# A change to a kernel

A Trainium2 kernel in raw Bass. Each change is traced through the code before it is run; then its result is given, and at the end why.

## The inputs

From the reference program:

~~~python
D_MODEL = 2048
BATCH = 1
SEQ = 256
DEPTH = 1
MIX_WIDTH = D_MODEL
GDN_WIDTH = MIX_WIDTH // 2
GDN_HEAD_DIM = 128
GDN_HEADS = GDN_WIDTH // GDN_HEAD_DIM
GDN_CHUNK = 64
CONV_WIDTH = 4
RG_WIDTH = MIX_WIDTH - GDN_WIDTH
RG_BLOCKS = 8
RG_BLOCK_DIM = RG_WIDTH // RG_BLOCKS
LRU_C = 8.0
N_GROUPS = 4
EXPERTS_PER_GROUP = 8
N_EXPERTS = N_GROUPS * EXPERTS_PER_GROUP
TOP_K = 2
EXPERT_FF = D_MODEL // 4
NORM_EPS = 1e-6
IN_COLS = 4 * GDN_WIDTH + 2 * GDN_HEADS + 2 * RG_WIDTH
kernel_name = "hymba_gdn_rglru_hmoe_block"
~~~

The reference program's inputs, by name, type and shape:

~~~text
x: float32 [1, 256, 2048]
norm_mix_w: float32 [1, 2048]
w_in: float32 [1, 2048, 6160]
gdn_conv_w: float32 [1, 4, 3072]
gdn_a_log: float32 [1, 8]
gdn_dt_bias: float32 [1, 8]
gdn_norm_w: float32 [1, 128]
rg_conv_w: float32 [1, 4, 1024]
rg_conv_b: float32 [1, 1024]
rg_w_rgate: float32 [1, 8, 128, 128]
rg_b_rgate: float32 [1, 1024]
rg_w_igate: float32 [1, 8, 128, 128]
rg_b_igate: float32 [1, 1024]
rg_lambda: float32 [1, 1024]
rg_norm_w: float32 [1, 1024]
w_out: float32 [1, 2048, 2048]
norm_ffn_w: float32 [1, 2048]
router_w_group: float32 [1, 2048, 4]
router_b_group: float32 [1, 4]
router_w_expert: float32 [1, 2048, 32]
router_b_expert: float32 [1, 32]
expert_w1: float32 [1, 32, 2048, 512]
expert_w3: float32 [1, 32, 2048, 512]
expert_w2: float32 [1, 32, 512, 2048]
norm_final_w: float32 [2048]
~~~

## The kernel

This version passes the check below. Parts that the changes do not touch are left out, as marked.

~~~python
from contextlib import ExitStack
import numpy as np
import concourse.bass as bass
from concourse import mybir
F32 = mybir.dt.float32
F32R = mybir.dt.float32r
I32 = mybir.dt.int32
BF16 = mybir.dt.bfloat16
U32 = mybir.dt.uint32
ALU = mybir.AluOpType
ACT = mybir.ActivationFunctionType
AX = mybir.AxisListType
P = 128
D = 2048
T = 256
NT = T // P
KD = D // P
NH = 8
HD = 128
TAPS = 4
GW = NH * HD
NG = 4
EG = 8
NE = NG * EG
FF = 512
FC = FF // P
SLOTS = 64
PIECE = 2048
RING = 3
COMB = (6, 7, 0, 1)
WOUT = [(n, c) for n in range(4) for c in (0, 2)] + [(n, c) for n in range(4) for c in (1, 3)]
LEVELS = 7
EPS = 1e-6
# ... lines 34 to 36 left out
HD2 = D // 2
# ... lines 38 to 42 left out
C_ID = 0
C_BIG = C_ID + P
C_LV = C_BIG + P
C_TRI = C_LV + LEVELS * P
C_ONE = C_TRI + P
C_IO = C_ONE + P
C_GRP = C_IO + SLOTS + 1
C_SEL = C_GRP + NE
C_END = C_SEL + 16
# ... lines 52 to 56 left out
Q_LAM = 19
Q_RGN = 20
Q_NG = 21
Q_OFF = 23
Q_BETA = 24
NQ = 26
def constants():
    c = np.zeros((P, C_END), np.float32)
    j, i = np.meshgrid(np.arange(P), np.arange(P), indexing="ij")
# ... lines 66 to 69 left out
        c[:, C_LV + l * P:C_LV + (l + 1) * P] = (j // (2 * b) == i // (2 * b)) & (j // b % 2 == 0) & (i // b % 2 == 1)
    c[:, C_TRI:C_TRI + P] = j < i
# ... lines 72 to 78 stand in the diff
        self.eng, self.sem, self.base, self.n = eng, sem, 0, 0
    def __call__(self, ins):
# ... lines 81 to 98 left out
def build(nc, ins, out, slots=SLOTS):
    (x, norm_mix_w, w_in, gdn_conv_w, gdn_a_log, gdn_dt_bias, gdn_norm_w, rg_conv_w, rg_conv_b, rg_w_rgate,
     rg_b_rgate, rg_w_igate, rg_b_igate, rg_lambda, rg_norm_w, w_out, norm_ffn_w, router_w_group,
     router_b_group, router_w_expert, router_b_expert, expert_w1, expert_w3, expert_w2, norm_final_w, const) = ins
    with ExitStack() as ctx:
        def sb(name, shape, dt=F32):
            return ctx.enter_context(nc.sbuf_tensor(name, shape, dt))
        def sem(name):
            return ctx.enter_context(nc.semaphore(name))
        bank = [ctx.enter_context(nc.psum_tensor(f"bank{i}", [P, 512], F32)) for i in range(8)]
        with ExitStack() as rounded:
            def sbr(name, shape):
                return rounded.enter_context(nc.sbuf_tensor(name, shape, F32R))
            parts = sbr("act_parts", [P, 2, KD, T])
            wparts = sbr("w_parts", [P, RING, 2, PIECE])
            sbr("ew5_r", [P, 4096])
            fw_r = sbr("fw_r", [P, 6 * 2048])
# ... lines 116 to 122 left out
        hT = sb("hT", [P, KD, T])
        mixT = sb("mixT", [P, KD, T])
        cst = sb("cst", [P, C_END])
# ... lines 126 to 130 left out
            def take(self, *dims):
                n = int(np.prod(dims))
                a = self.ap[:, self.at:self.at + n]
                self.at += n
                assert self.at <= self.size, (self.at, self.size)
                if len(dims) == 1:
                    return a
                names = "abcd"[:len(dims)]
                return a.rearrange(f"p ({' '.join(names)}) -> p {' '.join(names)}", **dict(zip(names, dims)))
        raw = fw[:, 0:RING * PIECE].rearrange("p (s n) -> p s n", s=RING)
# ... lines 141 to 170 left out
        prm = R6.take(NQ, NH)
# ... lines 172 to 174 left out
        mixw = sb("mixw", [P, KD])
        ffnw = sb("ffnw", [P, KD])
        sums = sb("sums", [P, NT, 4])
        k1 = sb("k1", [P, NT])
        wk = sb("wk", [P, NT])
        cqc = sb("cqc", [P, NT])
        rk = sb("rk", [P, NT])
        sdk = sb("sdk", [P, NT])
        oss = sb("oss", [P, NT])
        fr = sb("fr", [P, NT])
        fi = sb("fi", [P, NT])
# ... lines 186 to 204 stand in the diff
        px = fw_r[:, 6144:8192].rearrange("p (q k t) -> p q k t", q=2, k=4)
        wfin = fw[:, 0:D]
        ahead = [fw[:, 6144:8192], spare[:, :]]
        rw = cst[:, C_BIG:C_BIG + KD * 36].rearrange("p (k n) -> p k n", k=KD)
        rb = cst[:, C_BIG + KD * 36:C_BIG + KD * 36 + 36]
        R4 = Region(misc[:, D:], 640)
# ... lines 211 to 218 left out
        slot = R4.take(NT, NE + 2)
# ... lines 220 to 236 left out
        R5r = Region(parts[:, 0].rearrange("p a b -> p (a b)"), 4096)
        R5r.at = R5.at - NT * 2 * 3 * SLOTS
# ... lines 239 to 242 left out
        xT = hT[:, :, :]
        junk2 = fw[:, D:2 * D]
        junk3 = cst[:, C_BIG + KD * 36 + 36:C_BIG + KD * 36 + 548]
        ident = cst[:, C_ID:C_ID + P]
# ... lines 247 to 253 stand in the diff
        s_high = sem("s_high")
        s_restD = sem("s_restD")
        s_hH = sem("s_hH")
        s_hL = sem("s_hL")
# ... lines 258 to 264 left out
        s_init = sem("s_init")
        s_vecT = sem("s_vecT")
# ... lines 267 to 278 stand in the diff
        s_prm = sem("s_prm")
        s_proj = sem("s_proj")
# ... lines 281 to 283 left out
        s_evac = sem("s_evac")
        s_rx = sem("s_rx")
# ... lines 286 to 292 stand in the diff
        s_rgmm = sem("s_rgmm")
        s_ri = sem("s_ri")
# ... lines 295 to 317 left out
        s_r1m = sem("s_r1m")
        s_r1 = sem("s_r1")
# ... lines 320 to 326 stand in the diff
        s_yrt = sem("s_yrt")
        s_yr = sem("s_yr")
# ... lines 329 to 331 left out
        s_ph = sem("s_ph")
        s_k1 = sem("s_k1")
# ... lines 334 to 340 stand in the diff
        s_rw = sem("s_rw")
        s_hss = sem("s_hss")
# ... lines 343 to 352 left out
        s_x3 = sem("s_x3")
        s_h2l = sem("s_h2l")
# ... lines 355 to 361 stand in the diff
        s_gex = sem("s_gex")
        s_route = sem("s_route")
# ... lines 364 to 373 left out
        s_placeT = sem("s_placeT")
        s_comb = sem("s_comb")
# ... lines 376 to 382 stand in the diff
        s_g = sem("s_g")
        s_Y = sem("s_Y")
# ... lines 385 to 391 left out
        w_in_v = w_in[0].rearrange("(k p) n -> p k n", p=P)
        BLOCK_COL = [0, GW, 2 * GW, 3 * GW, 4 * GW + 2 * NH, 5 * GW + 2 * NH]
        x_v = x[0].rearrange("(t p) d -> p t d", p=P)
        w_out_v = w_out[0].rearrange("(k p) n -> p k n", p=P)
        out_v = out[0].rearrange("(t p) d -> p t d", p=P)
# ... lines 397 to 420 stand in the diff
                sp.dma_start(raw[:, b % RING].rearrange("p (k n) -> p k n", k=KD),
                             w_in_v[:, :, bass.ds(h * P + BLOCK_COL[b], P)]).then_inc(s_win[b % RING], 16)
            def load_rg(h):
                sp.dma_start(rgw[:, 0, :], rg_w_rgate[0, h]).then_inc(s_rgw, 16)
                sp.dma_start(rgw[:, 1, :], rg_w_igate[0, h]).then_inc(s_rgw, 16)
            for b in range(6):
# ... lines 427 to 437 stand in the diff
            with sp.Fori(1, NH) as h:
                for b in range(6):
# ... lines 440 to 446 left out
            for m, (n, c) in enumerate(WOUT):
                slot_free(NH * 6 + m)
                sp.dma_start(raw[:, m % RING].rearrange("p (k n) -> p k n", k=4),
                             w_out_v[:, c * 4:c * 4 + 4, n * 512:(n + 1) * 512]).then_inc(s_win[m % RING], 16)
                if m == RING - 1:
                    sp.wait_ge(s_prm, 1)
                    sp.dma_start(x2, x_v).then_inc(s_x2r, 16)
                    sp.dma_start(ffnp[:, :], norm_ffn_w[0].rearrange("(p k) -> p k", k=KD)).then_inc(s_ffnp, 16)
                if m == 10:
# ... lines 456 to 459 left out
                    sp.dma_start(rb[:, 0:NG], router_b_group.broadcast_to([P, NG])).then_inc(s_rw, 16)
                    sp.dma_start(rb[:, NG:], router_b_expert.broadcast_to([P, NE])).then_inc(s_rw, 16)
# ... lines 462 to 473 left out
            sp.dma_start(ahead[0], expert_piece(AHEAD, 0)[:, 0:D]).then_inc(s_ahead, 16)
            sp.wait_ge(s_mix, 2 * NH)
            sp.dma_start(ahead[1], expert_piece(AHEAD, 0)[:, D:D + 1024]).then_inc(s_ahead, 16)
# ... lines 477 to 511 left out
            sp.dma_start(wfin, norm_final_w.rearrange("(a d) -> a d", a=1).broadcast_to([P, D])).then_inc(s_wfin, 16)
# ... lines 513 to 518 left out
        def _(pe):
            def mm(o, l, r, start, stop):
# ... lines 521 to 546 stand in the diff
                for b in range(6):
                    o = bank[b % 2][:, 0:T]
                    wait_piece(h * 6 + b)
                    if b >= 2 or not isinstance(h, int):
# ... lines 551 to 556 stand in the diff
                        if k == KD - 1:
                            l.then_inc(s_proj, 1)
                        yield
            def keys(h):
                pe.wait_ge(s_silu, h * 3 + 2)
                mm(bank[5][:, :], cq[:, 1, 0:P], cq[:, 0:2, :].rearrange("p b i -> p (b i)"), True, True)
                mm(bank[4][:, 0:T], cq[:, 1, P:T], cq[:, 0:2, P:T], True, True).then_inc(s_kk, 1)
# ... lines 564 to 575 left out
            def gates(h):
# ... lines 577 to 580 left out
                mm(bank[6][:, T:], rgw[:, 1, :], xc, True, True).then_inc(s_rgmm, 1)
# ... lines 582 to 586 left out
            def square_sums(h):
                pe.wait_ge(s_sqy, h + 1)
                mm(bank[6][:, 0:T], ones, sqy, True, True).then_inc(s_ssy, 1)
            def heads(h, fill, last_done, nxt):
# ... lines 591 to 621 left out
                mm(bank[5][:, 0:P], tt[:, 1, 0, :], vt[:, 0, :], True, True).then_inc(s_y0m, 1)
                fill(4)
                pe.wait_ge(s_y0, h + 1)
                mm(bank[5][:, P:2 * P], A[:, 1, 1, :], yv[:, 0, :], True, True).then_inc(s_r1m, 1)
                pe.wait_ge(s_w, h + 1)
                mm(bank[7][:, 0:P], A[:, 0, 0, :], yv[:, 0, :], True, True)
                mm(bank[7][:, P:T], A[:, 0, 1, :], yv[:, 0, :], False, False)
                fill(4)
                pe.wait_ge(s_r1, h + 1)
                mm(bank[5][:, 2 * P:3 * P], tt[:, 1, 1, :], yv[:, 1, :], True, True).then_inc(s_y1m, 1)
                fill(4)
# ... lines 633 to 648 stand in the diff
                steps = project(i)
                def fill(n):
                    for _ in range(n):
                        next(steps, None)
                heads(i - 1, fill, not first, i)
                keys(i)
                for _ in steps:
# ... lines 656 to 684 left out
            steps = early()
# ... lines 686 to 790 left out
            def gate_slots():
                for pair in range(2):
                    at = pair * 4
# ... lines 794 to 921 left out
                    combine(pe.snap(r * NQUAD + (NQUAD - 1)), 1, t)
# ... lines 923 to 944 stand in the diff
                    act.wait_ge(s_proj, g - RING + 1)
# ... lines 946 to 961 stand in the diff
                if b == 3:
                    act.activation(thz, src, ACT.Tanh, scale=0.5)
                act.activation((th[:, 0], th[:, 1], th[:, 2], zr, xr, gg)[b], src, ACT.Copy).then_inc(s_evac, 1)
            def tanh_half(h, b):
                act.wait_ge(s_conv, h * 3 + b + 1)
                act.activation(th[:, b], cq[:, b], ACT.Tanh, scale=0.5).then_inc(s_th, 1)
            def squares(h):
                act.wait_ge(s_silu, h * 3 + 2)
                act.activation(sq, cq[:, 0, :], ACT.Square).then_inc(s_sq2, 1)
# ... lines 971 to 980 left out
            def roots(h):
# ... lines 982 to 986 left out
                act.activation(sqy, bank[6][:, 0:T], ACT.Sqrt, bias=eps_c[:, 0:1]).then_inc(s_yrt, 1)
# ... lines 988 to 998 left out
            def gates(h):
                act.wait_ge(s_rgmm, h + 1)
                act.wait_ge(s_ph, h + 1)
                act.activation(lru[:, 0], bank[6][:, 0:T], ACT.Tanh, scale=0.5, bias=ph_bias(0)).then_inc(s_ri, 1)
                act.activation(lru[:, 1], bank[6][:, T:], ACT.Tanh, scale=0.5, bias=ph_bias(1)).then_inc(s_ri, 1)
            def gelu_square(h):
                act.wait_ge(s_evac, h * 6 + 6)
                act.activation(gl2, gg, ACT.Square, scale=GELU_C ** 0.5).then_inc(s_gsq, 1)
            def factors(h):
# ... lines 1008 to 1010 left out
                act.activation(lru[:, 5], lru[:, 2], ACT.Tanh).then_inc(s_a, 1)
                act.wait_ge(s_gv, h + 1)
                act.activation(gl2, gl2, ACT.Tanh, scale=GELU_S).then_inc(s_gth, 1)
            def key_norms(h):
                act.wait_ge(s_k1, h + 1)
                act.activation(sdk[:, :], k1[:, :], ACT.Sqrt).then_inc(s_sdk, 1)
                act.wait_ge(s_m2, h + 1)
                act.activation(lru[:, 4], lru[:, 5], ACT.Sqrt, scale=-1.0).then_inc(s_mu, 1)
            def y_square(h):
                act.wait_ge(s_y, h + 1)
                act.activation(sqy, yb, ACT.Square, scale=0.5 * QSCALE).then_inc(s_sqy, 1)
            def heads(h, between):
                between(0)
                for lv in range(1, LEVELS):
                    act.wait_ge(s_P, h * (LEVELS - 1) + lv)
                    act.activation(pm, bank[3][:, T:].rearrange("p (t i) -> p t i", t=NT), ACT.Copy).then_inc(s_Pc, 1)
                    between(lv)
                act.wait_ge(s_y0m, h + 1)
                act.activation(yv[:, 0, :], bank[5][:, 0:P], ACT.Copy).then_inc(s_y0, 1)
                between(LEVELS)
                act.wait_ge(s_y1m, h + 1)
                act.activation(yv[:, 2, :], bank[5][:, 2 * P:3 * P], ACT.Copy).then_inc(s_y1, 1)
# ... lines 1033 to 1044 stand in the diff
            gelu_square(0)
            gates(0)
            PER = 2
            def body(i, first):
                h = i - 1
                def between(n):
                    if n == 0:
                        high(h * 6 + 8, 2, h * 2 + 3, (0,))
                    elif n == 1:
# ... lines 1054 to 1095 left out
            act.activation(px[:, 0], mixT[:, 0:4, :], ACT.Copy).then_inc(s_mixH, 1)
# ... lines 1097 to 1144 left out
            def row_squares(n, t):
                act.activation(junk3, x2[:, t, n * 512:(n + 1) * 512], ACT.Square,
                               accum_out=sums[:, t, n:n + 1]).then_inc(s_sums, 1)
# ... lines 1148 to 1175 left out
            for t in range(NT):
                act.activation(le[:, t, 0:NG], lg[:, t, 0:NG], ACT.Exp, bias=gts[:, t, 0:1],
                               accum_out=gts[:, t, 1:2])
# ... lines 1179 to 1183 left out
            def gate_slots(n):
                act.wait_ge(s_gsm, n + 1)
                for side in range(2):
                    rows = slice(side * 64, side * 64 + SLOTS)
# ... lines 1188 to 1191 left out
            def gathered(n, banks):
                for g in (1, 3, 5, 7):
                    act.wait_ge(s_xg, n * 8 + g + 1)
                    for c in range(2):
                        l = act.activation(xT[:, 2 * g + c, :], bank[banks[g]][:, c * T:(c + 1) * T], ACT.Copy,
                                           scale=ffnp[:, 2 * g + c:2 * g + c + 1])
                    l.then_inc(s_xeA, 1)
            def quad(n, last):
                for j in range(QUAD):
# ... lines 1201 to 1204 left out
                    act.activation(hs, bank[2][:, :], ACT.Copy, scale=gs[:, j:j + 1]).then_inc(s_hs, 1)
                    act.wait_ge(s_HT, e + 1)
                    act.activation(eth, bank[3][:, :].rearrange("p (k i) -> p k i", k=FC)[:, :, 0:SLOTS],
                                   ACT.Tanh, scale=0.5).then_inc(s_eth, 1)
# ... lines 1209 to 1218 left out
                    for i in range(2):
# ... lines 1220 to 1223 left out
                        for side in range(2):
                            act.activation(y_hi[side * 64:side * 64 + 64, side ^ (j % 2), i * 512:(i + 1) * 512],
                                           bank[4 + i][side * 64:side * 64 + 64, :], ACT.Copy).then_inc(s_yeA, 1)
# ... lines 1227 to 1233 left out
            for t in range(NT):
                act.wait_ge(s_add[t], rounds * (4 * NP))
                link(act.activation(junk2, x2[:, t], ACT.Square, accum_out=stat[:, t:t + 1]))
                act.activation(stat[:, 2 + t:3 + t], stat[:, t:t + 1], ACT.Sqrt, scale=1.0 / D,
                               bias=eps_c[:, 0:1]).then_inc(s_frt, 1)
        @block.vector
        def _(dve):
            link = Link(dve, l_dve)
            V = nc.vector
            def log1p(out_, u, tmp, x2_, r_):
                link(V.tensor_scalar(tmp, u, 2.0, None, ALU.add))
                link(V.reciprocal(r_, tmp))
                link(V.tensor_tensor(tmp, u, r_, ALU.mult))
                link(V.tensor_tensor(x2_, tmp, tmp, ALU.mult))
                link(V.tensor_scalar(r_, x2_, 2.0 / 15, None, ALU.mult))
                for c in (13, 11, 9, 7, 5, 3):
# ... lines 1250 to 1309 stand in the diff
                    if s == 0:
                        if q == "rx":
                            i = V.tensor_scalar(o, src, pc[:, Q_RGC + j:Q_RGC + j + 1], pc[:, Q_CB:Q_CB + 1],
                                                ALU.mult, ALU.add)
# ... lines 1314 to 1316 left out
                    else:
                        w = pc[:, Q_RGC + j:Q_RGC + j + 1] if q == "rx" else pc[:, j * 3 + q:j * 3 + q + 1]
                        i = V.scalar_tensor_tensor(o[:, s:], src[:, 0:T - s], w, o[:, s:], ALU.mult, ALU.add)
# ... lines 1320 to 1327 left out
            def conv(h, b):
                dve.wait_ge(s_evac, h * 6 + b + 1)
                conv_taps(h, cq[:, b], th[:, b], b, s_conv)
            def silu(h, b):
                dve.wait_ge(s_th, h * 3 + b + 1)
                V.scalar_tensor_tensor(cq[:, b], th[:, b], 1.0, cq[:, b], ALU.add, ALU.mult).then_inc(s_silu, 1)
# ... lines 1334 to 1338 left out
            def head_params(h):
                V.tensor_copy(ph[:, :], prm[:, :, h]).then_inc(s_ph, 1)
                dve.wait_ge(s_ph, h + 1)
            def gates(h):
                dve.wait_ge(s_gsq, h + 1)
                V.scalar_tensor_tensor(gl2, gl2, 1.0, gg, ALU.add, ALU.mult).then_inc(s_gv, 1)
                dve.wait_ge(s_ri, h * 2 + 2)
                V.tensor_scalar(lru[:, 2], lru[:, 0], 1.0, ph[:, Q_LAM:Q_LAM + 1], ALU.add, ALU.mult).then_inc(s_la, 1)
            def factors(h):
# ... lines 1348 to 1350 left out
                V.scalar_tensor_tensor(lru[:, 5], lru[:, 4], 1.0, lru[:, 5], ALU.add, ALU.mult).then_inc(s_m2, 1)
# ... lines 1352 to 1363 left out
            def finish(h, rgn):
# ... lines 1365 to 1368 left out
                V.reciprocal(sqy, sqy).then_inc(s_yr, 1)
# ... lines 1370 to 1372 left out
            def system(h):
# ... lines 1374 to 1378 left out
                V.scalar_tensor_tensor(A[:, :, 2, :], bank[4][:, 0:T].rearrange("p (b i) -> p b i", b=2), wk[:, 1:2],
                                       Dk[:, 2:3, :].broadcast_to([P, 2, P]), ALU.mult, ALU.mult).then_inc(s_aa, 1)
# ... lines 1381 to 1384 left out
                V.tensor_tensor(tt[:, 1], idb_, atm[:, 0], ALU.subtract).then_inc(s_X, 1)
# ... lines 1386 to 1391 left out
            def query_norms(h):
                dve.wait_ge(s_ssm, h + 1)
                V.tensor_scalar(cqc[:, :], bank[4][:, T + NT:T + 2 * NT], 4.0 * HD * EPS, 16.0 * HD * EPS * EPS,
                                ALU.mult, ALU.add).then_inc(s_w, 1)
                dve.wait_ge(s_w, h + 1)
            def heads(h, between):
                LU = LEVELS - 1
                between(0)
                for lv in range(1, LEVELS):
                    dve.wait_ge(s_U, h * LU + lv)
                    u = bank[2][:, :].rearrange("p (b t i) -> p b t i", b=2, t=NT)
                    if lv < LU - 1:
                        V.tensor_tensor(tt[:, 0], tt[:, 0], u[:, 0], ALU.subtract).then_inc(s_T, 1)
# ... lines 1405 to 1407 left out
                    elif lv == LU - 1:
                        V.tensor_tensor(tt, tt, u, ALU.subtract).then_inc(s_T, 1)
                    else:
                        dve.wait_ge(s_T, h * LU + LU)
                        V.tensor_tensor(tt[:, 1], tt[:, 1], u[:, 1], ALU.subtract).then_inc(s_X, 1)
# ... lines 1413 to 1415 left out
                V.tensor_tensor(yv[:, 1, :], vt[:, 1, :], bank[5][:, P:2 * P], ALU.subtract).then_inc(s_r1, 1)
                between(LEVELS)
            def recur(h):
                link(V.scalar_tensor_tensor(lru[:, 1], lru[:, 1], 1.0, xc, ALU.add, ALU.mult))
                dve.wait_ge(s_mu, h + 1)
                link(V.scalar_tensor_tensor(lru[:, 2], lru[:, 1], 0.5, lru[:, 4], ALU.mult, ALU.mult))
# ... lines 1422 to 1445 stand in the diff
            norm_sums(0)
            head_params(0)
            system(0)
            def body(i, first):
                h = i - 1
                def between(n):
                    if n == 0:
                        gates(h)
                    elif n == 1:
# ... lines 1455 to 1493 left out
            V.tensor_tensor(px[:, 1], mixT[:, 0:4, :], px[:, 0], ALU.subtract).then_inc(s_mixL, 1)
# ... lines 1495 to 1584 left out
            at = {}
# ... lines 1586 to 1723 left out
            def quad(n, q, first, last):
                b3 = bank[3][:, :].rearrange("p (k i) -> p k i", k=FC)
                for j in range(QUAD):
# ... lines 1727 to 1747 left out
                    for i in range(2):
                        for side in range(2):
                            half = side ^ (j % 2)
                            rows, cols = slice(side * 64, side * 64 + 64), slice(i * 512, (i + 1) * 512)
# ... lines 1752 to 1775 left out
        def _(pool):
# ... lines 1777 to 1822 left out
~~~

## The check

Each version is built for the chip and then run in the instruction-level simulator with its race detector on. The run must end, and the outputs must be finite and agree with the reference within bounds. A version can fail by a data race, a semaphore race, a deadlock, NaN or inf, wrong values, a read of memory that it has not written, or a refusal by the build. The simulator fills memory that was never written with NaN and refuses most reads of bytes that still belong to an earlier tile.

## Change 1, to the kernel above

~~~diff
--- before.py
+++ after.py
@@ -72,7 +72,7 @@
     c[:, C_ONE:C_ONE + P] = 1
     c[:, C_IO:C_IO + SLOTS + 1] = np.arange(SLOTS + 1)
     c[:, C_GRP:C_GRP + NE] = np.arange(NE) // EG
-    c[:16, C_SEL:C_SEL + 16] = np.eye(16)
+    c[:32, C_SEL:C_SEL + 16] = np.concatenate([np.eye(16)] * 2)
     return c
 class Link:
     def __init__(self, eng, sem):
@@ -186,19 +186,29 @@
         rgp = sb("rgp", [P, 1])
         eps_c = sb("eps_c", [P, 2])
         stat = sb("stat", [P, 8])
-        rows = sb("rows", [16, 3, P])
+        rows = sb("rows", [NH, 3, P])
         gb = R1b.take(3, P)
-        rows_d = nc.dram_tensor("decay_rows", (16, 3 * P), F32, kind="Internal").ap()
+        rows_d = nc.dram_tensor("decay_rows", (NH, 3 * P), F32, kind="Internal").ap()
         xn = mixT[:, :, :].rearrange("p (t k) i -> p t (k i)", t=NT)
         R0 = Region(fw[:, RING * PIECE:], 6144)
         junk = R0.take(D)
         wba = R0.take(KD, 16)
         vec = R0.take(2, P)
-        bar = R0.take(12, T)
-        tkn = R0.take(4, NT, 16)
-        lamt = R0.take(6, NH)
-        par16 = R0.take(4)
-        cmask = R0.take(T)
+        wbp_at = RING * PIECE + R0.at
+        R0.take(KD * 32)
+        wbp = fw_r[:, wbp_at:wbp_at + KD * 32].rearrange("p (k q n) -> p k q n", k=KD, q=2)
+        dg = R0.take(NT, P)
+        st = R0.take(12)
+        bas = R0.take(T)
+        zz, uu, eu, lp, lt1, lt2, sp3 = (R0.take(NT + 1, NH) for _ in range(7))
+        gk = R0.take(NT, NH)
+        bt = R0.take(NT, NH)
+        alog = R0.take(NH)
+        ealog = R0.take(NH)
+        dtb = R0.take(NH)
+        junkd = hT[:, 0:4, :].rearrange("p a b -> p (a b)")
+        below = cst[:, C_TRI:C_TRI + P]
+        sel = cst[0:32, C_SEL:C_SEL + 16]
         x2 = fw[:, 8192:12288].rearrange("p (t d) -> p t d", t=NT)
         hn_hi = [fw_r[:, D:2 * D], fw_r[:, 2 * D:3 * D]]
         hn_lo = [misc_r[:, 0:D], fw_r[:, 0:D]]
@@ -247,7 +257,15 @@
         ones = cst[:, C_ONE:C_ONE + P]
         FIRST = (0, 1, 4, 5, 6, 0, 1, 4)
         s_cst = sem("s_cst")
-        s_x = sem("s_x")
+        s_x = [sem(f"s_xin{i}") for i in range(2)]
+        s_id = sem("s_id")
+        s_xsum = sem("s_xsum")
+        s_wbH = sem("s_wbH")
+        s_wbL = sem("s_wbL")
+        s_bas = sem("s_bas")
+        s_tok = sem("s_tok")
+        s_bu = sem("s_bu")
+        s_gk = sem("s_gk")
         s_vec = sem("s_vec")
         s_wba = sem("s_wba")
         s_win = [sem(f"s_win{b}") for b in range(RING)]
@@ -267,12 +285,9 @@
         s_xss = sem("s_xss")
         s_xh = sem("s_xh")
         s_xT = sem("s_xT")
-        s_hT = sem("s_hT")
-        s_hTa = sem("s_hTa")
         s_ba = sem("s_ba")
         s_bath = sem("s_bath")
         s_barow = sem("s_barow")
-        s_lex = sem("s_lex")
         s_par = sem("s_par")
         s_alog = sem("s_alog")
         s_tokT = sem("s_tokT")
@@ -286,7 +301,6 @@
         s_gsq = sem("s_gsq")
         s_gv = sem("s_gv")
         s_gth = sem("s_gth")
-        s_gate = sem("s_gate")
         s_rows = sem("s_rows")
         s_gbm = sem("s_gbm")
         s_gb = sem("s_gb")
@@ -320,7 +334,6 @@
         s_y1m = sem("s_y1m")
         s_y1 = sem("s_y1")
         s_o = sem("s_o")
-        s_oss = sem("s_oss")
         s_sqy = sem("s_sqy")
         s_ssy = sem("s_ssy")
         s_rt = sem("s_rt")
@@ -334,7 +347,6 @@
         s_mix = sem("s_mix")
         l_dve = sem("l_dve")
         l_act = sem("l_act")
-        l_pool = sem("l_pool")
         s_x2r = sem("s_x2r")
         s_x2 = sem("s_x2")
         s_ffnp = sem("s_ffnp")
@@ -355,7 +367,6 @@
         s_turn = sem("s_turn")
         s_cnt = sem("s_cnt")
         s_tri = sem("s_tri")
-        s_mask = sem("s_mask")
         s_h2T = sem("s_h2T")
         s_h2mm = sem("s_h2mm")
         s_lgt = sem("s_lgt")
@@ -376,7 +387,6 @@
         s_add = [sem("s_add0"), sem("s_add1")]
         s_xeA = sem("s_xeA")
         s_xeD = sem("s_xeD")
-        s_H = sem("s_H")
         s_hs = sem("s_hs")
         s_HT = sem("s_HT")
         s_eth = sem("s_eth")
@@ -397,24 +407,9 @@
         CAP = slots
         @block.sync
         def _(sp):
-            sp.dma_start(xn, x_v).then_inc(s_x, 16)
-            sp.dma_start(cst[:, :], const).then_inc(s_cst, 16)
-            rv = [(vec[0:96, 0, :], gdn_conv_w[0].rearrange("j (b h p) -> (j b h) p", p=P, h=NH)),
-                  (vec[0:32, 1, :], rg_conv_w[0].rearrange("j (h p) -> (j h) p", p=P)),
-                  (vec[32:40, 1, :], rg_conv_b[0].rearrange("(h p) -> h p", p=P)),
-                  (vec[40:48, 1, :], rg_b_rgate[0].rearrange("(h p) -> h p", p=P)),
-                  (vec[48:56, 1, :], rg_b_igate[0].rearrange("(h p) -> h p", p=P)),
-                  (vec[56:64, 1, :], rg_lambda[0].rearrange("(h p) -> h p", p=P)),
-                  (vec[64:72, 1, :], rg_norm_w[0].rearrange("(h p) -> h p", p=P)),
-                  (vec[72:88, 1, :], norm_mix_w[0].rearrange("(h p) -> h p", p=P)),
-                  (vec[88:89, 1, :], gdn_norm_w),
-                  (vec[89:105, 1, :], norm_ffn_w[0].rearrange("(h p) -> h p", p=P))]
-            for to, of in rv:
-                sp.dma_start(to, of).then_inc(s_vec, 16)
-            sp.dma_start(wba, w_in_v[:, :, 4 * GW:4 * GW + 2 * NH]).then_inc(s_wba, 16)
-            sp.wait_ge(s_init, 1)
-            sp.dma_start(par16[8:16, 0:1], gdn_a_log.rearrange("a h -> h a")).then_inc(s_alog, 16)
-            sp.dma_start(par16[8:16, 1:2], gdn_dt_bias.rearrange("a h -> h a")).then_inc(s_alog, 16)
+            for t in range(NT):
+                sp.dma_start(xn[:, t], x_v[:, t]).then_inc(s_x[t], 16)
+            sp.dma_start(cst[:, 0:P], const[:, 0:P]).then_inc(s_id, 16)
             def slot_free(g):
                 sp.wait_ge(s_restD, g - RING + 1)
             def load_block(h, b):
@@ -427,11 +422,14 @@
                 if b >= RING:
                     slot_free(b)
                 load_block(0, b)
+                if b == 0:
+                    sp.dma_start(wba, w_in_v[:, :, 4 * GW:4 * GW + 2 * NH]).then_inc(s_wba, 16)
+                    sp.dma_start(cst[:, P:], const[:, P:]).then_inc(s_cst, 16)
             load_rg(0)
             def load_decay(h):
                 sp.dma_start(gb.rearrange("p a b -> p (a b)"),
-                             rows_d[bass.ds(h + NH, 1), :].broadcast_to([P, 3 * P])).then_inc(s_gb, 16)
-            sp.wait_ge(s_barow, 2)
+                             rows_d[bass.ds(h, 1), :].broadcast_to([P, 3 * P])).then_inc(s_gb, 16)
+            sp.wait_ge(s_barow, 1)
             sp.dma_start(rows_d, rows.rearrange("p a b -> p (a b)")).then_inc(s_rows, 16)
             sp.wait_ge(s_rows, 16)
             load_decay(0)
@@ -521,26 +519,47 @@
                 return nc.tensor.matmul(o, l, r, start=start, stop=stop, skip_group_check=True)
             def tr(o, i, n=P):
                 return nc.tensor.transpose(o, i, ident[0:n, 0:n])
-            pe.wait_ge(s_cst, 16)
+            pe.wait_ge(s_id, 16)
             pe.wait_ge(s_vec, 16 * 10)
             tr(bank[7][:, 0:96], vec[0:96, 0, :], 96)
             tr(bank[7][:, 96:201], vec[0:105, 1, :], 105).then_inc(s_vecT, 1)
-            for k2 in range(KD // 2):
-                if k2 == 0:
-                    pe.wait_ge(s_xh, NT)
-                if k2 >= 4:
-                    pe.wait_ge(s_hT if k2 % 2 == 0 else s_hTa, (k2 - 4) // 2 + 1)
+            def scaled_T(k2, t):
                 for k in range(2):
-                    for t in range(NT):
-                        l = tr(bank[k2 % 4][:, (k * NT + t) * P:(k * NT + t + 1) * P],
-                               xn[:, t, (2 * k2 + k) * P:(2 * k2 + k + 1) * P])
-                l.then_inc(s_xT, 1)
-            pe.wait_ge(s_hT, 4)
-            pe.wait_ge(s_hTa, 4)
-            pe.wait_ge(s_wba, 16)
-            for k in range(KD):
-                l = mm(bank[4][0:16, 0:T], wba[:, k, :], hT[:, k, :], k == 0, k == KD - 1)
-            l.then_inc(s_ba, 1)
+                    l = mm(bank[k2 if k2 < 7 else 1][:, (k * NT + t) * P:(k * NT + t + 1) * P],
+                           xn[:, t, (2 * k2 + k) * P:(2 * k2 + k + 1) * P], dg[:, t, :], True, True)
+                return l
+            for t in range(NT):
+                pe.wait_ge(s_xh, t + 1)
+                for k2 in range(7):
+                    l = scaled_T(k2, t)
+                    if t == NT - 1:
+                        l.then_inc(s_xT, 1)
+            pe.wait_ge(s_hL, 2)
+            for t in range(NT):
+                l = scaled_T(7, t)
+            l.then_inc(s_xT, 1)
+            def beta_decay(ks):
+                for k in ks:
+                    mm(bank[2][0:32, 0:T], wbp[:, k].rearrange("p q n -> p (q n)"), parts[:, 0, k, :], k == 0, k == KD - 1)
+                    l = mm(bank[2][0:16, 0:T], wbp[:, k, 0, :], parts[:, 1, k, :], False, k == KD - 1)
+                return l
+            def token_major():
+                pe.wait_ge(s_cst, 16)
+                pe.wait_ge(s_bas, 1)
+                for t in range(NT):
+                    l = mm(bank[6][:, 32 + t * 16:48 + t * 16], bas[0:32, t * P:(t + 1) * P], sel, True, True)
+                l.then_inc(s_tok, 1)
+            def running_sums():
+                pe.wait_ge(s_gk, 1)
+                g = gk.rearrange("p t h -> p (t h)")
+                mm(bank[6][:, 0:16], below, g, True, False)
+                mm(bank[6][:, 0:16], ident, g, False, True)
+                mm(bank[6][:, 16:24], ones, gk[:, 0, :], True, True)
+                for t in range(NT):
+                    o = bank[6][0:NH, T + t * P:T + (t + 1) * P]
+                    mm(o, gk[:, t, :], below, True, False)
+                    l = mm(o, gk[:, t, :], ident, False, True)
+                l.then_inc(s_tokT, 1)
             def wait_piece(g):
                 pe.wait_ge(s_restD, g + 1)
             def project(h):
@@ -551,6 +570,8 @@
                         pe.wait_ge(s_evac, h * 6 + b - 1)
                     w = wparts[:, b % RING].rearrange("p a (k n) -> p a k n", k=KD)
                     for k in range(KD):
+                        if isinstance(h, int) and h == 0 and b == 0 and k % 2 == 0:
+                            pe.wait_ge(s_hL, k // 2 + 1)
                         mm(o, w[:, 0, k, :], parts[:, 0, k, :], k == 0, False)
                         mm(o, w[:, 0, k, :], parts[:, 1, k, :], False, False)
                         l = mm(o, w[:, 1, k, :], parts[:, 0, k, :], False, k == KD - 1)
@@ -633,16 +654,20 @@
                 pe.wait_ge(s_y1, h + 1)
                 mm(bank[7][:, P:T], A[:, 0, 2, :], yv[:, 2, :], False, True).then_inc(s_o, 1)
                 fill(8)
+            pe.wait_ge(s_wbL, 1)
             pe.wait_ge(s_hL, 4)
-            for _ in project(0):
+            beta_decay(range(0, 8))
+            steps = project(0)
+            for n in range(6 * KD):
+                next(steps)
+                if n == KD - 1:
+                    beta_decay(range(8, KD)).then_inc(s_ba, 1)
+                elif n == KD + 7:
+                    token_major()
+                elif n == 3 * KD - 1:
+                    running_sums()
+            for _ in steps:
                 pass
-            pe.wait_ge(s_barow, 2)
-            for q, of in enumerate((8, 9, 7)):
-                for t in range(NT):
-                    l = tr(bank[7][:, (q * NT + t) * 16:(q * NT + t + 1) * 16],
-                           bar[0:16, of, t * P:(t + 1) * P], 16)
-            l.then_inc(s_tokT, 1)
-            pe.wait_ge(s_barow, 1)
             keys(0)
             gates(0)
             def body(i, first):
@@ -923,22 +948,29 @@
         @block.scalar
         def _(act):
             link = Link(act, l_act)
-            act.wait_ge(s_x, 16)
+            rv = [(vec[0:96, 0, :], gdn_conv_w[0].rearrange("j (b h p) -> (j b h) p", p=P, h=NH)),
+                  (vec[0:32, 1, :], rg_conv_w[0].rearrange("j (h p) -> (j h) p", p=P)),
+                  (vec[32:40, 1, :], rg_conv_b[0].rearrange("(h p) -> h p", p=P)),
+                  (vec[40:48, 1, :], rg_b_rgate[0].rearrange("(h p) -> h p", p=P)),
+                  (vec[48:56, 1, :], rg_b_igate[0].rearrange("(h p) -> h p", p=P)),
+                  (vec[56:64, 1, :], rg_lambda[0].rearrange("(h p) -> h p", p=P)),
+                  (vec[64:72, 1, :], rg_norm_w[0].rearrange("(h p) -> h p", p=P)),
+                  (vec[72:88, 1, :], norm_mix_w[0].rearrange("(h p) -> h p", p=P)),
+                  (vec[88:89, 1, :], gdn_norm_w),
+                  (vec[89:105, 1, :], norm_ffn_w[0].rearrange("(h p) -> h p", p=P))]
+            for to, of in rv:
+                act.dma_start(to, of).then_inc(s_vec, 16)
             act.wait_ge(s_init, 1)
-            for t in range(NT):
-                link(act.activation(junk, xn[:, t], ACT.Square, accum_out=stat[:, t:t + 1]))
-            act.activation(stat[:, 2:4], stat[:, 0:2], ACT.Sqrt, scale=1.0 / D, bias=eps_c[:, 0:1]).then_inc(s_xss, 1)
-            act.wait_ge(s_par, 1)
-            for k2 in range(1, KD // 2, 2):
-                act.wait_ge(s_xT, k2 + 1)
-                for k in range(2):
-                    l = act.activation(hT[:, 2 * k2 + k, :], bank[k2 % 4][:, k * T:(k + 1) * T], ACT.Copy,
-                                       scale=mixw[:, 2 * k2 + k:2 * k2 + k + 1])
-                l.then_inc(s_hTa, 1)
-            for c in range(4):
-                act.wait_ge(s_hT, c + 1)
-                act.wait_ge(s_hTa, c + 1)
-                act.activation(parts[:, 0, c * 4:c * 4 + 4, :], hT[:, c * 4:c * 4 + 4, :], ACT.Copy).then_inc(s_hH, 1)
+            act.activation(st[:, 8:9], eps_c[:, 0:1], ACT.Sqrt)
+            act.wait_ge(s_x[0], 16)
+            link(act.activation(junk, xn[:, 0], ACT.Square, accum_out=st[:, 0:1]))
+            act.activation(st[:, 4:5], st[:, 0:1], ACT.Sqrt, scale=1.0 / D, bias=eps_c[:, 0:1]).then_inc(s_xss, 1)
+            act.wait_ge(s_x[1], 16)
+            link(act.activation(junk[:, 0:HD2], xn[:, 1, 0:HD2], ACT.Square, accum_out=st[:, 1:2]))
+            act.wait_ge(s_xsum, 1)
+            act.activation(st[:, 5:6], st[:, 1:2], ACT.Sqrt, scale=1.0 / D, bias=st[:, 2:3]).then_inc(s_xss, 1)
+            act.dma_start(alog, gdn_a_log.broadcast_to([P, NH])).then_inc(s_alog, 16)
+            act.dma_start(dtb, gdn_dt_bias.broadcast_to([P, NH])).then_inc(s_alog, 16)
             def high(g, slot, use, halves=(0, 1)):
                 act.wait_ge(s_win[slot], use * 16)
                 if not (isinstance(g, int) and g < RING):
@@ -946,16 +978,33 @@
                 for i in halves:
                     cols = slice(i * PIECE // 2, (i + 1) * PIECE // 2)
                     act.activation(wparts[:, slot, 0, cols], raw[:, slot, cols], ACT.Copy).then_inc(s_high, 1)
-            for g in range(RING):
-                high(g, g, 1)
+            act.wait_ge(s_par, 1)
+            for k2 in range(KD // 2):
+                act.wait_ge(s_xT, k2 + 1)
+                for k in range(2):
+                    l = act.activation(parts[:, 0, 2 * k2 + k, :], bank[k2 if k2 < 7 else 1][:, k * T:(k + 1) * T], ACT.Copy,
+                                       scale=mixw[:, 2 * k2 + k:2 * k2 + k + 1])
+                l.then_inc(s_hH, 1)
+                if k2 == 3:
+                    act.wait_ge(s_wba, 16)
+                    act.activation(wbp[:, :, 0, :], wba, ACT.Copy).then_inc(s_wbH, 1)
+                    high(0, 0, 1)
+            high(1, 1, 1)
+            high(2, 2, 1)
             act.wait_ge(s_alog, 32)
-            act.activation(par16[0:16, 2:3], par16[0:16, 0:1], ACT.Exp).then_inc(s_lex, 1)
-            act.wait_ge(s_par, 2)
-            act.activation(lamt[:, 1], lamt[:, 0], ACT.Exp, scale=-1.0).then_inc(s_lex, 1)
-            act.wait_ge(s_ba, 1)
-            act.activation(bar[0:16, 0], bank[4][0:16, 0:T], ACT.Tanh, scale=0.5).then_inc(s_bath, 1)
-            act.wait_ge(s_barow, 1)
-            act.activation(bar[0:16, 3], bar[0:16, 2], ACT.Exp, scale=-1.0).then_inc(s_bath, 1)
+            act.activation(ealog, alog, ACT.Exp)
+            def beta_decay():
+                act.wait_ge(s_ba, 1)
+                act.activation(bas[0:32, :], bank[2][0:32, 0:T], ACT.Copy).then_inc(s_bas, 1)
+            def beta_decay_exp():
+                act.wait_ge(s_tok, 1)
+                act.activation(bt, bank[6][:, 32:64].rearrange("p (t n) -> p t n", t=NT)[:, :, 0:NH], ACT.Tanh, scale=0.5)
+                act.wait_ge(s_bu, 1)
+                act.activation(eu, uu, ACT.Exp, scale=-1.0).then_inc(s_bath, 1)
+            def decay_rows():
+                act.wait_ge(s_tokT, 1)
+                act.activation(rows[:, 0:NT], bank[6][0:NH, T:].rearrange("p (t i) -> p t i", t=NT), ACT.Copy)
+                act.activation(rows[:, NT], bank[6][0:NH, T + P:], ACT.Copy).then_inc(s_barow, 1)
             def evac(h, b):
                 act.wait_ge(s_proj, h * 6 + b + 1)
                 src = bank[b % 2][:, 0:T]
@@ -1033,12 +1082,23 @@
                 between(LEVELS + 1)
             def ph_bias(i):
                 return ph[:, Q_BR + i:Q_BR + i + 1]
-            for b in range(6):
-                evac(0, b)
-                if b < 5:
-                    high(b + RING, b % RING, b // RING + 2)
-                if 1 <= b <= 3:
-                    tanh_half(0, b - 1)
+            evac(0, 0)
+            beta_decay()
+            high(3, 0, 2)
+            beta_decay_exp()
+            tanh_half(0, 0)
+            evac(0, 1)
+            high(4, 1, 2)
+            tanh_half(0, 1)
+            evac(0, 2)
+            decay_rows()
+            high(5, 2, 2)
+            tanh_half(0, 2)
+            evac(0, 3)
+            high(6, 0, 3)
+            evac(0, 4)
+            high(7, 1, 3)
+            evac(0, 5)
             squares(0)
             act.wait_ge(s_prm, 2)
             decays(0)
@@ -1250,60 +1310,64 @@
                     link(V.scalar_tensor_tensor(r_, r_, 2.0 / c, x2_, ALU.add, ALU.mult))
                 link(V.scalar_tensor_tensor(out_, r_, 2.0, tmp, ALU.add, ALU.mult))
             V.memset(eps_c[:, 0:1], EPS)
-            V.memset(eps_c[:, 1:2], 4 * EPS)
-            link(V.memset(par16, 0.0))
-            link(V.memset(cmask, 1.0))
-            V.memset(cmask.rearrange("p (c i) -> p c i", c=NT)[:, :, 0:1], 0.0).then_inc(s_init, 1)
+            V.memset(eps_c[:, 1:2], 4 * EPS).then_inc(s_init, 1)
+            dve.wait_ge(s_xss, 1)
+            link(V.reciprocal(st[:, 6:7], st[:, 4:5]))
+            dve.wait_ge(s_id, 16)
+            V.tensor_scalar(dg[:, 0], ident, st[:, 6:7], None, ALU.mult).then_inc(s_xh, 1)
+            dve.wait_ge(s_x[1], 16)
+            xh = xn[:, 1, HD2:]
+            V.tensor_tensor_reduce(junkd, xh, xh, 1.0 / D, EPS, ALU.mult, ALU.add, st[:, 2:3]).then_inc(s_xsum, 1)
+            dve.wait_ge(s_xss, 2)
+            link(V.reciprocal(st[:, 7:8], st[:, 5:6]))
+            V.tensor_scalar(dg[:, 1], ident, st[:, 7:8], None, ALU.mult).then_inc(s_xh, 1)
             dve.wait_ge(s_vecT, 1)
             V.tensor_copy(mixw[:, :], bank[7][:, 168:184]).then_inc(s_par, 1)
-            link(V.tensor_copy(lamt[:, 1], bank[7][:, 152:160]))
-            V.scalar_tensor_tensor(lamt[:, 0], lamt[:, 1], -1.0, lamt[:, 1], ALU.mult, ALU.max).then_inc(s_par, 1)
-            V.tensor_scalar(lamt[:, 2], bank[7][:, 152:160], -1.0, 0.0, ALU.mult, ALU.max)
+            dve.wait_ge(s_par, 1)
+            def rest(g, slot):
+                dve.wait_ge(s_high, g * 2 + 2)
+                V.tensor_tensor(wparts[:, slot, 1, :], raw[:, slot, :], wparts[:, slot, 0, :],
+                                ALU.subtract).then_inc(s_restD, 1)
+            for k2 in range(KD // 2):
+                dve.wait_ge(s_hH, k2 + 1)
+                for k in range(2):
+                    l = V.scalar_tensor_tensor(parts[:, 1, 2 * k2 + k, :], bank[k2 if k2 < 7 else 1][:, k * T:(k + 1) * T],
+                                               mixw[:, 2 * k2 + k:2 * k2 + k + 1], parts[:, 0, 2 * k2 + k, :],
+                                               ALU.mult, ALU.subtract)
+                l.then_inc(s_hL, 1)
+                if k2 == 3:
+                    dve.wait_ge(s_wbH, 1)
+                    V.tensor_tensor(wbp[:, :, 1, :], wba, wbp[:, :, 0, :], ALU.subtract).then_inc(s_wbL, 1)
+                    rest(0, 0)
+            rest(1, 1)
+            V.tensor_scalar(zz[:, NT, :], bank[7][:, 152:160], -1.0, None, ALU.mult)
             V.tensor_copy(prm[:, 0:Q_BR, :], bank[7][:, 0:Q_BR * NH].rearrange("p (q h) -> p q h", h=NH))
             V.tensor_scalar(prm[:, Q_BR:Q_LAM, :], bank[7][:, Q_BR * NH:Q_LAM * NH].rearrange("p (q h) -> p q h", h=NH),
                             0.5, None, ALU.mult)
             V.tensor_scalar(prm[:, Q_RGN, :], bank[7][:, 160:168], 0.5, None, ALU.mult)
             V.tensor_scalar(gnw[:, :], bank[7][:, 184:185], 0.5, None, ALU.mult)
-            V.tensor_copy(ffnw[:, :], bank[7][:, 185:201])
-            dve.wait_ge(s_xss, 1)
-            link(V.reciprocal(stat[:, 4:6], stat[:, 2:4]))
-            for t in range(NT):
-                V.tensor_scalar(xn[:, t], xn[:, t], stat[:, 4 + t:5 + t], None, ALU.mult).then_inc(s_xh, 1)
-            for k2 in range(0, KD // 2, 2):
-                dve.wait_ge(s_xT, k2 + 1)
-                for k in range(2):
-                    l = V.tensor_scalar(hT[:, 2 * k2 + k, :], bank[k2 % 4][:, k * T:(k + 1) * T],
-                                        mixw[:, 2 * k2 + k:2 * k2 + k + 1], None, ALU.mult)
-                l.then_inc(s_hT, 1)
-            for c in range(4):
-                dve.wait_ge(s_hH, c + 1)
-                V.tensor_tensor(parts[:, 1, c * 4:c * 4 + 4, :], hT[:, c * 4:c * 4 + 4, :],
-                                parts[:, 0, c * 4:c * 4 + 4, :], ALU.subtract).then_inc(s_hL, 1)
-            def rest(g, slot):
-                dve.wait_ge(s_high, g * 2 + 2)
-                V.tensor_tensor(wparts[:, slot, 1, :], raw[:, slot, :], wparts[:, slot, 0, :],
-                                ALU.subtract).then_inc(s_restD, 1)
-            for g in range(RING):
-                rest(g, g)
-            B = [bar[0:16, i] for i in range(12)]
-            dve.wait_ge(s_bath, 1)
-            dve.wait_ge(s_alog, 32)
-            link(V.tensor_scalar(B[9], B[0], 0.5, 0.5, ALU.mult, ALU.add))
-            link(V.tensor_scalar(B[1], bank[4][0:16, 0:T], par16[0:16, 1:2], None, ALU.add))
-            V.scalar_tensor_tensor(B[2], B[1], -1.0, B[1], ALU.mult, ALU.max).then_inc(s_barow, 1)
-            V.tensor_scalar(B[4], B[1], 0.0, None, ALU.max)
-            link(V.tensor_scalar(par16[0:16, 3:4], par16[0:16, 2:3], -1.0, None, ALU.mult))
-            dve.wait_ge(s_bath, 2)
-            log1p(B[6], B[3], B[5], B[7], B[0])
-            rest(3, 0)
-            link(V.tensor_tensor(B[5], B[4], B[6], ALU.add))
-            link(V.tensor_scalar(B[6], B[5], par16[0:16, 3:4], None, ALU.mult))
-            link(V.tensor_tensor_scan(B[8], cmask[0:16, :], B[6], 0.0, ALU.mult, ALU.add))
-            b8 = B[8].rearrange("p (c i) -> p c i", c=NT)
-            V.tensor_copy(rows[:, 0:NT], b8)
-            link(V.tensor_copy(rows[:, NT], B[8][:, P:T]))
-            V.tensor_tensor(B[7].rearrange("p (c i) -> p c i", c=NT), b8[:, :, P - 1:P].broadcast_to([16, NT, P]),
-                            b8, ALU.subtract).then_inc(s_barow, 1)
+            link(V.tensor_copy(ffnw[:, :], bank[7][:, 185:201]))
+            rest(2, 2)
+            def all_tokens(a):
+                return a.rearrange("p (a h) -> p a h", a=1).broadcast_to([P, NT, NH])
+            def decay_inputs():
+                dve.wait_ge(s_tok, 1)
+                dve.wait_ge(s_alog, 32)
+                link(V.tensor_tensor(zz[:, 0:NT], bank[6][:, 32:64].rearrange("p (t n) -> p t n", t=NT)[:, :, NH:],
+                                     all_tokens(dtb), ALU.add))
+                V.scalar_tensor_tensor(uu, zz, -1.0, zz, ALU.mult, ALU.max).then_inc(s_bu, 1)
+            def decay_steps():
+                dve.wait_ge(s_bath, 1)
+                log1p(lp, eu, lt1, lt2, sp3)
+                link(V.scalar_tensor_tensor(sp3, zz, 0.0, lp, ALU.max, ALU.add))
+                V.scalar_tensor_tensor(gk, sp3[:, 0:NT], -1.0, all_tokens(ealog), ALU.mult, ALU.mult).then_inc(s_gk, 1)
+                V.tensor_scalar(prm[:, Q_LAM, :], sp3[:, NT, :], -0.5 * 8.0, None, ALU.mult)
+                V.tensor_scalar(prm[:, Q_BETA:Q_BETA + NT, :], bt, 0.5, 0.5, ALU.mult, ALU.add)
+            def decay_columns():
+                dve.wait_ge(s_tokT, 1)
+                link(V.tensor_scalar(prm[:, Q_NG:Q_NG + NT, :], bank[6][:, 0:16].rearrange("p (t h) -> p t h", t=NT),
+                                     -1.0, None, ALU.mult))
+                V.tensor_tensor(prm[:, Q_OFF, :], prm[:, Q_NG, :], bank[6][:, 16:24], ALU.add).then_inc(s_prm, 1)
             def conv_taps(h, o, src, q, step):
                 for j in range(TAPS - 1, -1, -1):
                     s = TAPS - 1 - j
@@ -1422,24 +1486,22 @@
                 link(V.tensor_tensor_scan(lru[:, 0], lru[:, 3], lru[:, 2], 0.0, ALU.mult, ALU.add))
                 V.tensor_tensor(yb, lru[:, 0], gg, ALU.mult).then_inc(s_y, 1)
             params(0)
-            for b in range(3):
-                conv(0, b)
-                if b:
-                    rest(b + 3, b)
-                silu(0, b)
-            dve.wait_ge(s_lex, 2)
-            log1p(lamt[:, 3], lamt[:, 1], lamt[:, 4], lamt[:, 5], lamt[:, 0])
-            link(V.tensor_tensor(lamt[:, 4], lamt[:, 2], lamt[:, 3], ALU.add))
-            V.tensor_scalar(prm[:, Q_LAM, :], lamt[:, 4], -0.5 * 8.0, None, ALU.mult)
+            conv(0, 0)
+            decay_inputs()
+            rest(3, 0)
+            decay_steps()
+            silu(0, 0)
+            conv(0, 1)
+            rest(4, 1)
+            silu(0, 1)
+            decay_columns()
+            conv(0, 2)
+            rest(5, 2)
+            silu(0, 2)
             rest(6, 0)
             conv_rx(0)
             rest(7, 1)
             silu_z(0)
-            dve.wait_ge(s_tokT, 1)
-            link(V.tensor_copy(tkn, bank[7][:, 0:P].rearrange("p (q t i) -> p q t i", q=4, t=NT)))
-            V.tensor_scalar(prm[:, Q_NG:Q_NG + NT, :], tkn[:, 0, :, NH:], -1.0, None, ALU.mult)
-            V.tensor_copy(prm[:, Q_OFF, :], tkn[:, 2, 0, NH:])
-            V.tensor_copy(prm[:, Q_BETA:Q_BETA + NT, :], tkn[:, 1, :, 0:NH]).then_inc(s_prm, 1)
             dve.wait_ge(s_prm, 1)
             V.tensor_copy(pc[:, Q_NG:], prm[:, Q_NG:, 0]).then_inc(s_prm, 1)
             dve.wait_ge(s_prm, 2)
~~~

### Trace

1. Hunks in order.
- `constants`: `C_SEL` becomes two stacked 16-row identities.
- Buffers: `rows` and `rows_d` shrink to `NH` rows. `R0` drops `bar`, `tkn`, `lamt`, `par16` and `cmask`, and gains `wbp` (F32R), `dg`, `st`, `bas`, `zz`…`sp3`, `gk`, `bt`, `alog`, `ealog` and `dtb`. `junkd` lies in `hT`.
- Semaphores: `s_x` is a pair; `s_id`, `s_xsum`, `s_wbH`, `s_wbL`, `s_bas`, `s_tok`, `s_bu` and `s_gk` are new; several are removed.
- SP: x in two loads, the constants in two, `wba` after block 0, row `h` instead of `h + NH`, one `s_barow`.
- PE: `scaled_T` into banks 0-6 and 1, `beta_decay` in bank 2, tokens and running sums in bank 6.
- ACT: vector DMAs, statistics, `parts` high, and the exp, token and row steps.
- DVE: `dg`, `parts` low, decay steps, and a new order for head 0.

2. Space of `R0`: 2048+256+256 = 2560; `wbp` 512 gives 3072; `dg` 256, `st` 12 and `bas` 256 give 3596; seven tiles of 3·8 give 3764; 16+16+8+8+8 give 3820, below 6144. `wbp_at` = 6144+2560 = 8704 and ends at 9216, inside `fw_r` (12288). The bytes match the reserved `R0.take(KD * 32)`, given that `fw_r` and `fw` share a base, which `hn_hi` and `x2` also use. `junkd` is 4·256 = 1024 = `HD2`.

3. Statistics. ACT waits `s_init`, then `s_x[0]`; the square is linked before the root, which increments `s_xss`. DVE links the reciprocal, waits `s_id`, and writes `dg[:, 0]`. For t=1, ACT squares the first half, DVE reduces the second with scale 1/D and seed EPS, and ACT uses `bias=st[:, 2:3]` after `s_xsum`. The sum is sum1/D + sum2/D + EPS, the same value. No cycle: DVE's reduction waits only for `s_x[1]`.

4. Transposes. `xn.T @ dg` gives feature-major scaled tokens. Seven banks take t=0 columns, then t=1, each with `start=True`. Could the second start spoil the first? The Trainium skill's PSUM page says `first_mm` clears bits and not data, and nothing accumulates there, so no. Bank 7 keeps the parameter vectors. k2=7 reuses bank 1 after `pe.wait_ge(s_hL, 2)`; `s_hL`=2 follows DVE's read of k2=1, which follows `s_hH`=2 from ACT. Both readers of bank 1 are done.

5. `parts`. ACT waits `s_xT` k2+1 and increments `s_hH` after both columns; DVE then reads that bank while ACT moves to the next one. `mixw` is guarded by `s_par` on both engines. At k2=3, `wbp` high waits `s_wba` and `wbp` low waits `s_wbH`. PE waits `s_wbL` and `s_hL` 4 before `beta_decay(range(0, 8))`, so bank 2 (k2=2) is read and k=0…7 exist. In block 0, k=14 waits `s_hL` 8, which covers the second `beta_decay` and also bank 1 for block 1.

6. Accumulation in bank 2: the first matmul has M=32 with start, so quadrant 0 is cleared and rows 0-15 and 16-31 are set. The M=16 matmul adds to rows 0-15. Project block 0 runs in bank 0 in between, which leaves bank 2's bits alone. Rows 0-15 hold hi·hi+hi·lo, rows 16-31 lo·hi; `sel` of 32 rows adds them. Every row of `bas[0:32]` is written.

7. Deadlock question. PE: block 0, `s_ba` at n=15, token step at n=23, sums at n=47. ACT: `evac(0,0)`, `s_bas`, `high(3)` (loaded after `s_restD` 1), then `s_tok` and `s_bu`. DVE: `conv(0,0)`, `s_tok`, `s_bu`, `rest(3)` on `s_high` 8, then `s_bath`, `s_gk`. PE's block 2 needs `s_restD` 3, made before these, and `s_evac` 1. Then `s_gk` releases `s_tokT`; ACT reaches `decay_rows` after `evac(0,2)`, whose `s_proj` 3 precedes the sums. SP needs `s_barow` 1 before block 6, and ACT asks for block 6 only in `high(6)`, later. Block 5 needs `s_restD` 6, from `rest(5,2)`, which needs `high(5)` after `decay_rows`. No cycle.

8. Values. `below` plus `ident` gives the inclusive sum per 128 tokens. The rows form has out[h,i] by `gk` as stationary operand. `Q_OFF` = −cum + total of chunk 0, as `B[7]` transposed gave. `gk` = −softplus·exp(alog). `zz[:, NT]` = −lambda, and max(zz,0)+log1p(exp(−|zz|)) matches the old form. Beta columns are 0:8, decay columns 8:16. `rows[:, NT]` takes columns 384:512, chunk 1, as before.

9. Removed waits. `s_cst` covered other constants; now PE waits it in `token_major`, and ACT and DVE wait `s_tok` before head 0's masks. `ident` on DVE has `s_id`. `ealog` has no increment of its own; a later ACT instruction raises `s_bath`, and ACT is strict FIFO, so DVE sees it done. `dtb` on DVE has `s_alog` 32. All ten vector DMAs count to 160.

10. Bank 6 reuse. Token columns go in after `s_hL` 8, so k2=6 is read. `running_sums` starts after `s_gk`, which follows both token reads. `gates(0)` overwrites columns 0:T; its own waits are partly left out. PE's block 5 waits `s_evac` 4, after `decay_rows`. The DVE side rests on the wait for `xc`, whose writer `conv_rx(0)` stands after `decay_columns`; that line is left out.

11. A remaining question: after `s_tok`, ACT reads `bank[6][:, 32:64]` for `bt` while DVE reads it for `zz`; after `s_tokT`, ACT and DVE read bank 6 again at different columns. Nothing orders these reads. The Trainium skill says read-with-read collisions on one bank and quadrant raise an error on silicon. Memory contents are not changed by either side, so an ordinary race check has no conflicting write, yet a bank check could flag it. This stays open.

12. Same-engine chains: `log1p` is linked throughout, `sp3` is linked before `gk` and `Q_LAM`, and `Q_NG` before `Q_OFF`. Each DVE op has at most one PSUM tensor.

13. Weighing: no certain fault appears. The riskiest new write is k2=7 into bank 1, closed by `pe.wait_ge(s_hL, 2)`. The simultaneous bank 6 reads are the main residual risk. The forecast is a pass.

Verdict before the run: it passes the check (chance of passing: 77 in 100).

### Result

The version failed with a data race.

~~~text
PsumBankConflict: PSUM bank conflict (core 0): DVE READ(bank6) and the earlier Activation READ(bank6) both use PSUM bank 6, partitions 0-31, and nothing orders them: the earlier instruction is Activation instruction #46 and engine DVE is only synchronized with Activation instructions through #43.
Prior Instruction I-4718 : ACT Activation wait:S[s_tok]>=1 out=[dt.float32@fw_set+9924:[[12288, 128], [1, 16]]] in=[dt.float32@bank6_set+32:[[512, 128], [16, 2], [1, 8]], 0, 0.5, 0] func=ActivationFunctionType.Tanh 
Current Instruction I-5632 : DVE TensorTensor wait:S[s_alog]>=32 out=[dt.float32@fw_set+9740:[[12288, 128], [1, 16]]] in=[dt.float32@bank6_set+40:[[512, 128], [16, 2], [1, 8]], dt.float32@fw_set+9956:[[12288, 128], [0, 2], [1, 8]]] op=AluOpType.add  update:S[l_dve]++1
~~~

## Trying a fix

Step 11 found this: Activation #46, the Tanh into `bt`, and DVE's `zz` add share bank 6, partitions 0-31, after `s_tok`. ACT's read must follow `s_bu`. The twin after `s_tokT` needs `decay_columns` behind `s_barow`.

~~~diff
--- before.py
+++ after.py
@@ -999,6 +999,6 @@
             def beta_decay_exp():
                 act.wait_ge(s_tok, 1)
+                act.wait_ge(s_bu, 1)
                 act.activation(bt, bank[6][:, 32:64].rearrange("p (t n) -> p t n", t=NT)[:, :, 0:NH], ACT.Tanh, scale=0.5)
-                act.wait_ge(s_bu, 1)
                 act.activation(eu, uu, ACT.Exp, scale=-1.0).then_inc(s_bath, 1)
             def decay_rows():
@@ -1366,4 +1366,5 @@
             def decay_columns():
                 dve.wait_ge(s_tokT, 1)
+                dve.wait_ge(s_barow, 1)
                 link(V.tensor_scalar(prm[:, Q_NG:Q_NG + NT, :], bank[6][:, 0:16].rearrange("p (t h) -> p t h", t=NT),
                                      -1.0, None, ALU.mult))
~~~

`s_bu` rises after the linked `zz` read, and `s_barow` after both ACT row reads, so each pair gains an order. No cycle appears: `uu` needs nothing from the Tanh, and `decay_rows` needs only `s_evac` work, `s_conv` 2 and `s_gk`, all issued before `decay_columns`. The remaining risk is a second fault hidden so far, perhaps around left-out waits in `gates(0)` or the norms; a pass is likelier. Chance of passing: 82 in 100.

The patched version passed the check.

The pass confirms an order that the checker accepts; it was not run on a chip. The patch cures the fault and gives up two overlaps. No run tested the `s_barow` hunk alone. The forecast's "needs only `s_evac` work, `s_conv` 2 and `s_gk`" is false: ACT also waits for `s_bu`, `s_tokT`, and `s_win` in `high(3, 0, 2)` and `high(4, 1, 2)`. None of these needs `decay_columns`, so its conclusion stands.

## Why change 1 failed

Two engines may not be in one PSUM bank and 32-partition quadrant at once, even to read. The Trainium skill's PSUM page gives the rule. Before the change, DVE read the ACT-shared `bank[4]` only after `s_bath`, raised by ACT's Tanh, and DVE alone read the decay values from `bank[7]`. On a chip the overlap would be a risk too (not run): that page says such reads raise `PSUM_COLLISION` and mostly return wrong data.

The trace in hindsight. Step 11 found the pair and the rule, then left it open: "an ordinary race check has no conflicting write, yet a bank check could flag it". Step 13 demoted it to "the main residual risk" and forecast a pass. Its "no certain fault appears" was false: the forecast rested, unchecked, on the checker not reporting two reads.

Step 11's second pair, on `s_tokT`, was a real fault by the code as well, though the failing run stopped before reaching it. The patched version orders it.

Step 3's "waits only for `s_x[1]`" names only the wait next to the reduction. In program order the reduction also stands behind DVE's waits for `s_xss` 1 and `s_id`. Neither needs `s_xsum`, so there is still no cycle.

Step 9 rests the visibility of `ealog` on strict FIFO. The patched version keeps that code and passes, so it is not this failure.

The space sum in step 2 recounts correctly: the message's offsets 9740, 9924 and 9956 match `zz`, `bt` and `dtb` from base 6144.

To carry over. When a change makes two engines touch the same PSUM bank, for example ACT and DVE after one PE semaphore, list every such pair. Treat any two accesses in one 32-partition quadrant, two reads included, as a conflict unless one engine's completion gates the other.
